# A change to a kernel

A Trainium2 kernel in raw Bass. Each change is traced through the code before it is run; then its result is given, and at the end why.

## The inputs

From the reference program:

~~~python
D_MODEL = 1024
BATCH = 1
SEQ = 2048
DEPTH = 1
CHUNK = 64
POOL_WIDTH = D_MODEL // 2
N_POOL_GROUPS = 4
POOL_GROUP = POOL_WIDTH // N_POOL_GROUPS
POOL_WINDOWS = (2, 4, 8, 16)
CONV_WIDTH = D_MODEL // 2
CONV_K = 3
N_BRANCHES = 2
N_EXPERTS = 64
TOP_K = 8
EXPERT_HIDDEN = 256
SHARED_HIDDEN = 256
ROUTED_SCALE = 2.5
ROW_BLOCK = 128
EPS = 1e-6
IN_COLS = POOL_WIDTH + 3 * CONV_WIDTH + N_BRANCHES * D_MODEL
kernel_name = "hybrid_pool_shortconv_moe_block"
_drawn_inputs = setup_inputs
def setup_inputs(seed: int = 0) -> dict:
    key = jax.random.key(seed)
    ks = jax.random.split(key, 24)
    f32 = jnp.float32
    nrm = lambda k, shape, fan_in: jax.random.normal(k, shape, f32) * (fan_in ** -0.5)
    d = D_MODEL
    return {
        "x": jax.random.normal(ks[0], (BATCH, SEQ, d), f32),
        "g_mix": 1.0 + 0.05 * jax.random.normal(ks[1], (d,), f32),
        "w_in": nrm(ks[2], (d, IN_COLS), d),
        "b_gate": 0.05 * jax.random.normal(ks[3], (N_BRANCHES * d,), f32),
        "w_pool_group": nrm(ks[4], (N_POOL_GROUPS, POOL_GROUP, POOL_GROUP), POOL_GROUP),
        "pool_scale": 1.0 + 0.1 * jax.random.normal(ks[5], (POOL_WIDTH,), f32),
        "w_pool_out": nrm(ks[6], (POOL_WIDTH, d), POOL_WIDTH),
        "conv_w": nrm(ks[7], (CONV_K, CONV_WIDTH), CONV_K),
        "w_conv_out": nrm(ks[8], (CONV_WIDTH, d), CONV_WIDTH),
        "w_o": nrm(ks[9], (d, d), d),
        "g_ffn": 1.0 + 0.05 * jax.random.normal(ks[10], (d,), f32),
        "w_router": nrm(ks[11], (d, N_EXPERTS), d),
        "router_bias": 0.01 * jax.random.normal(ks[12], (N_EXPERTS,), f32),
        "e_gate": nrm(ks[13], (N_EXPERTS, d, EXPERT_HIDDEN), d),
        "e_up": nrm(ks[14], (N_EXPERTS, d, EXPERT_HIDDEN), d),
        "e_down": nrm(ks[15], (N_EXPERTS, EXPERT_HIDDEN, d), EXPERT_HIDDEN),
        "s_gate": nrm(ks[16], (d, SHARED_HIDDEN), d),
        "s_up": nrm(ks[17], (d, SHARED_HIDDEN), d),
        "s_down": nrm(ks[18], (SHARED_HIDDEN, d), SHARED_HIDDEN),
        "g_final": 1.0 + 0.05 * jax.random.normal(ks[19], (d,), f32),
    }
def setup_inputs(seed=0):
    import zlib
    import numpy as np
    out = dict(_drawn_inputs(seed))
    spreads = {}
    factors = {}
    for name, (base, spread) in spreads.items():
        noise = np.random.default_rng([zlib.crc32(name.encode()), seed]).standard_normal(out[name].shape)
        drawn = base * np.exp(spread * noise) if base else spread * noise
        out[name] = __import__('jax').numpy.asarray(drawn.astype(out[name].dtype))
    for name, factor in factors.items():
        out[name] = (out[name] * factor).astype(out[name].dtype)
    return out
~~~

## The kernel

This version passes the check below. Parts that the changes do not touch are left out, as marked.

~~~python
from contextlib import ExitStack
from typing import NamedTuple
import numpy as np
import concourse.bass as bass
from concourse import mybir
F32 = mybir.dt.float32
F32R = mybir.dt.float32r
BF16 = mybir.dt.bfloat16
I32 = mybir.dt.int32
U32 = mybir.dt.uint32
ALU = mybir.AluOpType
ACT = mybir.ActivationFunctionType
AX = mybir.AxisListType
P = 128
D = 1024
S = 2048
KD = D // P
T = 512
NCH = S // T
TT = T // P
NT = S // P
G = 4
WINDOWS = (2, 4, 8, 16)
HALO = 16
MT = D // P
UNITS = 48
MERGE0, BACK0 = 4 * G, 4 * G + 3 * MT
NE = 64
TOPK = 8
H = 256
SCALE = 2.5
EPS = 1e-6
SHARED_BLOCKS = S // P
AHEAD = 6
NBMAX = S * TOPK // P + 2 * NE - 8
NB = NBMAX + AHEAD
NBT = (NB + P - 1) // P
LINE = 16
Q = 4
DQ = D // Q
TILES = 4
ROWS = S
LISTS = NE + 2
SHARED_LIST = NE + 1
PIECES = 6
# ... lines 46 to 49 left out
def wait(eng, sem, value):
    if isinstance(value, int) and value <= 0:
        return
    eng.wait_ge(sem, value)
def carry(eng, marks):
    eng.sem_inc(marks[eng.engine.name], 1)
def ds1(i):
    return bass.ds(i, 1)
def inverse_root(nc, pool, dst, src, minus_half):
    nc.gpsimd.tensor_scalar(dst, src, EPS, None, ALU.add)
    pool.drain()
    return nc.gpsimd.tensor_tensor(dst, dst, minus_half[:, :], ALU.pow)
def build(nc, x, units, wgroup, pool_scale, conv_w, b_gate, g_mix, g_ffn, g_final, w_router,
          router_bias, experts, inv_count, ident, tri, iotas, out):
    acc = nc.dram_tensor("acc", [S + P, D], F32, kind="Internal").ap()
    h2_dram = nc.dram_tensor("h2_dram", [S + P, D], F32, kind="Internal").ap()
    acc_odd = nc.dram_tensor("acc_odd", [S + P, D], F32, kind="Internal").ap()
    lists = nc.dram_tensor("lists", [LISTS * ROWS, 2], I32, kind="Internal").ap()
    with ExitStack() as ctx:
        def sem(name):
            return ctx.enter_context(nc.semaphore(name))
        marks = {n: sem(f"mark_{n}") for n in ("Pool", "PE", "DVE", "SP", "Activation")}
        table = ctx.enter_context(nc.sbuf_tensor("table", [1, 2 * NB + 2], I32))
        slots = Slots(ctx.enter_context(nc.sbuf_tensor("slot_quarters", [P, NBT * P, Q], I32)),
                      ctx.enter_context(nc.sbuf_tensor("slot_token", [P, NBT * P], F32)),
                      ctx.enter_context(nc.sbuf_tensor("slot_weight", [P, NBT * P], F32)))
        expert_raw = ctx.enter_context(nc.sbuf_tensor("expert_raw", [P, PIECES, D], F32))
        piece_in = [sem(f"piece_in{p}") for p in range(PIECES)]
        route(nc, sem, marks, table, slots, expert_raw, piece_in, experts, acc, acc_odd, h2_dram, lists, x, units,
              wgroup, pool_scale, conv_w, b_gate, g_mix, g_ffn, w_router, router_bias, inv_count, ident, tri, iotas)
        mixture(nc, sem, marks, table, slots, expert_raw, piece_in, (acc, acc_odd), h2_dram, experts, ident,
                g_final, out)
def route(nc, sem, marks, table, slots, expert_raw, piece_in, experts, acc, acc_odd, h2_dram, lists, x, units,
          wgroup, pool_scale, conv_w, b_gate, g_mix, g_ffn, w_router, router_bias, inv_count, ident_in, tri_in, iotas):
    x_tiles = x.rearrange("(n p) d -> n p d", p=P)
    acc_chunks = acc[0:S, :].rearrange("(c i p) d -> c p i d", p=P, i=TT)
    x_chunks = x.rearrange("(c i p) d -> c p i d", p=P, i=TT)
    h2_tiles = h2_dram.rearrange("(n p) d -> n p d", p=P)
    list_blocks = lists.rearrange("(b p) two -> b (p two)", p=P)
    with ExitStack() as ctx:
        def sb(name, shape, dt=F32):
            return ctx.enter_context(nc.sbuf_tensor(name, shape, dt))
        ident = sb("eye", [P, P])
# ... lines 93 to 101 left out
        cw = sb("cw", [P, G, 3])
        bg = sb("bg", [P, 2 * MT])
        icnt = expert_raw[:, 5, 0:G * HALO].rearrange("p (g t) -> p g t", g=G)
        wg = sb("wg", [P, G, P])
        wgh = sb("wgh", [P, G, P], F32R)
        wgl = sb("wgl", [P, G, P], F32R)
        raw = sb("raw", [P, 2, D])
        uh = [sb(f"uh{s}", [P, KD, P], F32R) for s in range(2)]
        ul = [sb(f"ul{s}", [P, KD, P], F32R) for s in range(2)]
        hh = sb("hh", [P, KD, T], F32R)
        hl = sb("hl", [P, KD, T], F32R)
        ah = sb("ah", [P, G, T], F32R)
        al = sb("al", [P, G, T], F32R)
# ... lines 115 to 121 left out
        x2 = sb("x2", [P, TT, D])
# ... lines 123 to 125 left out
        YCOL, YTAIL = TT + 1, TT + 2
# ... lines 127 to 159 left out
        blank = hot[:, 0:4, :].bitcast(I32).rearrange("p k (b two) -> p (k b) two", two=2)
        shared_list = hot[:, 4, 0:2 * (S // P)].bitcast(I32).rearrange("p (b two) -> p b two", two=2)
        nblk_i = bg[0:NE, 0:1].bitcast(I32)
        nblk = bg[0:NE, 1:2]
        bend = bg[0:NE, 2:3]
        over = h2t[0:NE, :, :].rearrange("e k t -> e (k t)")[:, 0:NB]
        eid_f = raw[0:1, 1, NBT * P:NBT * P + NB]
        block_no, row_f, past = (bg[:, 8 + k * NBT:8 + (k + 1) * NBT] for k in range(3))
        first_f = cv[0:1, 0:NB]
        end_i = bg[0:NE, 3:4].bitcast(I32)
        odd = bg[0:NE, 4:5]
        spread = h2t[:, KD - Q:KD, :]
        row_i = sb("row_i", [P, NBT], I32)
        block_list = raw[:, 0, 0:NBT * 2 * P].bitcast(I32).rearrange("p (t w) -> p t w", t=NBT)
        block_tok = raw[:, 1, 0:NBT * P].rearrange("p (t w) -> p t w", t=NBT)
        part_i = sb("part_i", [P, 1], I32)
        quarter = sb("quarter", [P, 1])
        banks = [ctx.enter_context(nc.psum_tensor(f"bank{b}", [P, 512], F32)) for b in range(4)]
        ps_t = ctx.enter_context(nc.psum_tensor("ps_t", [P, 2, 512], F32))
        proj = [ps_t[:, 0, :], ps_t[:, 1, :]]
        ps_t8 = ps_t[:, :, :].rearrange("p b (k t) -> p (b k) t", t=P)
        ps_a = ctx.enter_context(nc.psum_tensor("ps_a", [P, 512], F32))
        ps_b = ctx.enter_context(nc.psum_tensor("ps_b", [P, 512], F32))
        const_in = sem("const_in")
# ... lines 184 to 189 left out
        raw_in = [sem("raw_in0"), sem("raw_in1")]
        unit_hi = sem("unit_hi")
# ... lines 192 to 195 left out
        acc_out = sem("acc_out")
        h2_out = sem("h2_out")
# ... lines 198 to 219 left out
        x2_added = sem("x2_added")
# ... lines 221 to 237 left out
        rows_ready = sem("rows_ready")
        block_in = [sem(f"block_in{t}") for t in range(NBT)]
        tok_float = sem("tok_float")
        tok_turned = sem("tok_turned")
        tok_ready = sem("tok_ready")
        tok_spread = sem("tok_spread")
        NCONST = 16 * 12
        SETS = 16 * (10 + S // P + 1)
        TAIL_HALVES = [(0, 0), (1, 0), (2, 0), (0, 1), (1, 1), (2, 1), (3, 0), (3, 1)]
        def first_turned(i, half):
            bank = (proj[half] if i % 2 == 0 else banks[half][:, :])
            return bank.rearrange("p (k t) -> p k t", t=P)
        def tail_unit(w):
            if w < 2:
                return tuple(u[w][:, :, :].rearrange("p (a b) n -> p a (b n)", a=2) for u in (uh, ul))
            if w < 6:
                return tuple(t[:, 2 * (w - 2):2 * (w - 1), :] for t in (hh, hl))
            return tuple(t[:, 2 * (w - 6):2 * (w - 5), :] for t in (ah, al))
        block = ctx.enter_context(nc.Block())
        @block.sync
        def _(sp):
            def load_unit(k, s, c):
                sp.wait_ge(unit_ready, k + (c * UNITS - 1))
                sp.dma_start(raw[:, s, :], units[ds1(k % UNITS)].rearrange("a p f -> p (a f)")
                             ).then_inc(raw_in[s], 16)
            def load_units(c, lo, hi):
                with sp.Fori(0, (hi - lo) // 2) as i:
                    for s in range(2):
                        load_unit(i * 2 + (lo + s), s, c)
            for i in range(2):
                sp.dma_start(x2[:, i:i + 1, :], x_chunks[0][:, i:i + 1, :]).then_inc(first_in[i], 16)
                if i == 0:
                    sp.dma_start(gmix[:, :], g_mix).then_inc(gmix_in, 16)
            sp.dma_start(ident[:, :], ident_in).then_inc(ident_in_sb, 16)
            sp.dma_start(x2[:, 2:TT, :], x_chunks[0][:, 2:TT, :]).then_inc(res_in, 16)
            for k in range(2):
                sp.dma_start(raw[:, k, :], units[k]).then_inc(raw_in[k], 16)
            for dst, src in ((wg, wgroup), (icnt, inv_count), (pscale[:, 0:G], pool_scale), (cw, conv_w),
                             (bg, b_gate), (tri, tri_in), (iota_j, iotas[2, 0:NE, :]),
                             (iota_e, iotas[1, :, 0:NE]),
                             (gffn, g_ffn), (wr, w_router), (rbias, router_bias)):
                sp.dma_start(dst[tuple(slice(None) for _ in src.shape)], src).then_inc(const_in, 16)
            sp.dma_start(ones[:, :], iotas[0, :, 0:P]).then_inc(const_in, 16)
            load_units(0, 2, UNITS)
            with sp.Fori(0, NCH - 1) as b:
                c = b + 1
                load_units(c, 0, 6)
                sp.wait_ge(x2_added, c * 8 + 4)
                sp.dma_start(acc_chunks[ds1(b)].rearrange("a p i d -> p (a i) d"),
                             x2[:, :, :]).then_inc(acc_out, 16)
                load_units(c, 6, BACK0)
                sp.wait_ge(acc_out, c * 16)
                carry(sp, marks)
                sp.wait_ge(y_normed, c * TT)
                carry(sp, marks)
                sp.dma_start(x2[:, :, :], x_chunks[ds1(c)].rearrange("a p i d -> p (a i) d")
                             ).then_inc(res_in, 16)
                load_units(c, BACK0, UNITS)
            sp.wait_ge(x_normed, NCH * TT + 1)
            carry(sp, marks)
            sp.wait_ge(x_in[1], 16 * (NCH * TT // 2 - 1))
            carry(sp, marks)
            sp.wait_ge(branches_read, NCH * MT + 1)
            for p in range(PIECES):
                sp.dma_start(expert_raw[:, p, :], experts[0][:, p, :]).then_inc(piece_in[p], 16)
            sp.wait_ge(x2_added, NCH * 8 + 4)
            sp.dma_start(acc_chunks[NCH - 1], x2[:, :, :]).then_inc(acc_out, 16)
            sp.wait_ge(acc_out, NCH * 16)
        @block.gpsimd
        def _(pool):
            def x_load(n, s):
                pool.wait_ge(x_turned, n - 1)
                carry(pool, marks)
                pool.dma_start(xin[s][:, :], x_tiles[ds1(n % NT)].rearrange("a p d -> p (a d)")
                               ).then_inc(x_in[s], 16)
            def x_norm(n, col):
                pool.wait_ge(x_mean, n + 1)
                carry(pool, marks)
                inverse_root(nc, pool, rstd[:, col:col + 1], mean[:, col:col + 1], minus_half
                             ).then_inc(x_rstd, 1)
            def y_norm(n, col=YCOL):
                pool.wait_ge(y_mean, n + 1)
                carry(pool, marks)
                inverse_root(nc, pool, rstd[:, col:col + 1], mean[:, col:col + 1],
                             minus_half).then_inc(y_rstd, 1)
# ... lines 323 to 359 left out
            def prep(c):
                for i in range(TT):
                    x_norm(c * TT + (TT + 1 + i), i + 1)
                    x_load(c * TT + (TT + 2 + i), i % 2)
            prep(0)
            pool.wait_ge(dram_set, SETS)
            pool.wait_ge(list_out, 16)
            pool.wait_ge(h2_out, 16)
            carry(pool, marks)
            def routed(before):
# ... lines 370 to 380 left out
            def tail_scatter(q):
                scatter(n + q, tail_dest[:, q, :], tail_pay[:, q, :, :])
            def tail_norm(q):
                col = slice(YTAIL + q, YTAIL + q + 1)
                pool.wait_ge(y_eps, q + 1)
                nc.gpsimd.tensor_tensor(rstd[:, col], mean[:, col], minus_half[:, :], ALU.pow).then_inc(y_rstd, 1)
            for q in range(3):
                tail_norm(q)
            tail_scatter(0)
            tail_norm(3)
            for q in range(1, TT):
                tail_scatter(q)
            pool.wait_ge(list_out, 16 * TOPK * NT + 16)
            for s in range(2):
                pool.wait_ge(x_in[s], 16 * (NCH * TT // 2 - 1))
            carry(pool, marks)
            pool.wait_ge(rows_ready, 1)
            carry(pool, marks)
            for t in range(NBT):
                w = min(P, NB - t * P)
                nc.gpsimd.indirect_dma_start(
                    block_list[0:w, t, :], None, list_blocks,
                    bass.IndirectOffsetOnAxis(ap=row_i[0:w, t:t + 1], axis=0)).then_inc(block_in[t], 16)
        @block.tensor
        def _(pe):
            def three(out_, sh, sl, vh, vl, first, last):
                nc.tensor.matmul(out_, sl, vh, start=first, stop=False)
                nc.tensor.matmul(out_, sh, vl, start=False, stop=False)
                return nc.tensor.matmul(out_, sh, vh, start=False, stop=last)
            def unit(u, k, out_):
# ... lines 411 to 585 left out
            pe.wait_ge(tab_a, 1)
            nc.tensor.matmul(banks[0][0:NE, 0:1], over[:, 0:NE], nblk[:, :], start=True, stop=True).then_inc(tab_b, 1)
            pe.wait_ge(tab_c, 1)
            for t in range(NBT):
                w = min(P, NB - t * P)
                for k, weight in ((0, ones[0:NE, 0:1]), (1, nblk[:, 0:1])):
                    last = nc.tensor.matmul(banks[3][0:w, k * NBT + t:k * NBT + t + 1],
                                            over[:, t * P:t * P + w], weight, start=True, stop=True)
            last.then_inc(cols_summed, 1)
            nc.tensor.matmul(banks[1][0:1, 0:NB], ones[0:NE, 0:1], over[:, :], start=True, stop=True)
            nc.tensor.matmul(banks[2][0:1, 0:NB], nblk[:, 0:1], over[:, :], start=True, stop=True
                             ).then_inc(tab_d, 1)
            pe.wait_ge(tok_float, 1)
            for t in range(NBT):
                w = min(P, NB - t * P)
                pe.wait_ge(block_in[t], 16)
                nc.tensor.transpose(proj[0][:, t * P:t * P + w], block_tok[0:w, t, :], ident[0:w, 0:w])
                last = nc.tensor.transpose(proj[1][:, t * P:t * P + w],
                                           block_list[0:w, t, :].bitcast(F32).rearrange(
                                               "b (p two) -> b p two", two=2)[:, :, 1], ident[0:w, 0:w])
            last.then_inc(tok_turned, 1)
            pe.wait_ge(tok_ready, 1)
            for g in range(Q):
                last = nc.tensor.matmul(banks[g][:, 0:NB], spread[:, g, :], slots.token[:, 0:NB],
                                        start=True, stop=True)
            last.then_inc(tok_spread, 1)
        @block.scalar
        def _(act):
            def copy(dst, src, **kw):
                return nc.scalar.activation(dst, src, ACT.Copy, **kw)
            def split_hi(u, k):
                s = k % 2
                if isinstance(u, int):
                    act.wait_ge(raw_in[s], 16 * (u // 2 + 1))
                wait(act, unit_done, u - 1)
                copy(uh[s][:, :, :].rearrange("p k n -> p (k n)"), raw[:, s, :]).then_inc(unit_hi, 1)
            def split_next(base, k):
                u = base + k + 2
                if not isinstance(u, int):
                    act.wait_ge(raw_in[k % 2], 8 * base + 16 * (k // 2 + 2))
                split_hi(u, k)
            def square(src, col, signal):
                act.drain()
                nc.scalar.activation(junk[:, :], src, ACT.Square, scale=float(D) ** -0.5,
                                     accum_out=mean[:, col]).then_inc(signal, 1)
            def x_high(n, tok):
                act.wait_ge(x_turned, n + 1)
                copy(hh[:, :, tok], ps_t8[:, :, :]).then_inc(x_hi, 1)
            def y_square(i, added, col=YCOL):
                act.wait_ge(x2_added, added)
# ... lines 636 to 639 left out
            def y_copy(n):
# ... lines 641 to 645 left out
                act.dma_start(h2_tiles[n] if isinstance(n, int) else
                              h2_tiles[ds1(n)].rearrange("a p d -> p (a d)"),
                              h2[:, :]).then_inc(h2_out, 16)
            def score(n):
                act.wait_ge(logits_done, n + 2)
                act.wait_ge(masked, n + 1)
                nc.scalar.activation(sc[:, :], banks[2][:, 0:NE], ACT.Sigmoid).then_inc(scored, 1)
            def a_high(c, g):
                act.wait_ge(mixed_done, c * G + g + 1)
                copy(ah[:, g, :], ps_a[:, :], scale=pscale[:, g:g + 1]).then_inc(a_hi, 1)
            def front(c, before=None):
                base = c * UNITS
# ... lines 658 to 723 left out
            act.wait_ge(const_in, NCONST)
            copy(wgh[:, :, :], wg[:, :, :]).then_inc(grp_hi, 1)
            act.wait_ge(rows_made, 1)
            act.dma_start(h2_dram[S:S + P, :], h2[:, :]).then_inc(h2_out, 16)
            act.wait_ge(x_in[0], 16)
            carry(act, marks)
# ... lines 730 to 736 left out
            c = NCH - 1
            n = c * TT
            u = c * UNITS + BACK0
            act.wait_ge(unit_done, u)
            for w in range(2, 8):
                act.wait_ge(raw_in[w % 2], 16 * ((u + w) // 2 + 1))
                copy(tail_unit(w)[0], raw[:, w % 2, :].rearrange("p (a n) -> p a n", a=2)
                     ).then_inc(unit_hi, 1)
            def tail_square(q):
                g = TAIL_HALVES.index((q, 1))
                y_square(q, c * 8 + TT + g + 1, YTAIL + q)
            tail_square(0)
            tail_square(1)
# ... lines 750 to 758 left out
            score(n + 3)
            act.wait_ge(h2_out, 16 * NT + 16)
        @block.vector
        def _(dve):
            V = nc.vector
            def split_lo(u, k):
                s = k % 2
                dve.wait_ge(unit_hi, u + 1)
                V.tensor_tensor(ul[s][:, :, :].rearrange("p k n -> p (k n)"), raw[:, s, :],
                                uh[s][:, :, :].rearrange("p k n -> p (k n)"), ALU.subtract
                                ).then_inc(unit_ready, 1)
            def x_scale(n, src, s, col):
                dve.wait_ge(x_rstd, n + 1)
                V.scalar_tensor_tensor(out=xin[s][:, :], in0=src, scalar=rstd[:, col],
                                       in1=gmix[:, :], op0=ALU.mult, op1=ALU.mult
                                       ).then_inc(x_normed, 1)
            def x_low(n, tok):
                dve.wait_ge(x_hi, n + 1)
                V.tensor_tensor(hl[:, :, tok], ps_t8[:, :, :], hh[:, :, tok], ALU.subtract
                                ).then_inc(x_split, 1)
            def y_scale(i, n, col=YCOL):
                dve.wait_ge(y_rstd, n + 1)
                dve.wait_ge(h2_out, n * 16 + 16)
                src = x2[:, i, :] if isinstance(i, int) else x2[:, ds1(i), :].rearrange(
                    "p a d -> p (a d)")
# ... lines 784 to 810 left out
            def a_low(c, g):
                dve.wait_ge(a_hi, c * G + g + 1)
                V.scalar_tensor_tensor(out=al[:, g, :], in0=ps_a[:, :], scalar=pscale[:, g:g + 1],
                                       in1=ah[:, g, :], op0=ALU.mult, op1=ALU.subtract
                                       ).then_inc(a_split, 1)
# ... lines 816 to 982 left out
            n = c * TT
            sums = [proj[0], proj[1], ps_a[:, :], ps_b[:, :]]
            dve.wait_ge(res_in, NCH * 16)
            def low(w):
                dve.wait_ge(unit_hi, c * UNITS + BACK0 + w + 1)
                hi_, lo_ = tail_unit(w)
                V.tensor_tensor(lo_, raw[:, w % 2, :].rearrange("p (a n) -> p a n", a=2), hi_,
                                ALU.subtract).then_inc(unit_ready, 1)
            def add_half(g):
                i, h = TAIL_HALVES[g]
                dve.wait_ge(half_done, g + 1)
                part = x2[:, i, h * (D // 2):(h + 1) * (D // 2)]
                V.tensor_tensor(part, part, sums[g % 4], ALU.add).then_inc(x2_added, 1)
            def tail_scale(q):
                col = slice(YTAIL + q, YTAIL + q + 1)
                dve.wait_ge(y_mean, n + q + 1)
                V.tensor_scalar(mean[:, col], mean[:, col], EPS, None, ALU.add).then_inc(y_eps, 1)
                y_scale(q, n + q, YTAIL + q)
            def tail_choose(q):
                choose(n + q, tail_pay[:, q, :, :], False)
            def tail_place(q):
                place(n + q, tail_dest[:, q, :])
# ... lines 1005 to 1058 left out
            dve.drain()
            V.tensor_tensor(row_f, row_f, past, ALU.add)
            dve.drain()
            V.tensor_scalar(row_i[:, :], row_f, float(LISTS * ROWS // P - 1), None, ALU.min
                            ).then_inc(rows_ready, 1)
            dve.wait_ge(tab_d, 1)
            eid_ps, first_ps = banks[1][0:1, 0:NB], banks[2][0:1, 0:NB]
            V.tensor_copy(table[:, 0:NB], eid_ps)
            V.tensor_scalar(eid_f[:, :], eid_ps, 1.0, None, ALU.add)
            V.tensor_tensor(first_f[:, :], first_ps, iota_j[0:1, :], ALU.is_equal)
            V.tensor_scalar(over[0:1, :], eid_ps, NE - 0.5, None, ALU.is_lt)
            V.tensor_copy(table[:, 2 * NB:2 * NB + 1], first_ps[:, NB - 1:NB])
            dve.drain()
# ... lines 1072 to 1077 left out
            for g in range(Q):
                V.tensor_copy(spread[:, g, :].rearrange("p (q t) -> p q t", q=Q),
                              ident[:, None, g * (P // Q):(g + 1) * (P // Q)].to_broadcast([P, Q, P // Q]))
            for t in range(NBT):
                w = min(P, NB - t * P)
                dve.wait_ge(block_in[t], 16)
                last = V.tensor_copy(block_tok[0:w, t, :], block_list[0:w, t, :].rearrange(
                    "b (p two) -> b p two", two=2)[:, :, 0])
            last.then_inc(tok_float, 1)
            dve.wait_ge(tok_turned, 1)
            V.tensor_copy(slots.token[:, 0:NB], proj[0][:, 0:NB]).then_inc(tok_ready, 1)
            V.tensor_copy(slots.weight[:, 0:NB], proj[1][:, 0:NB])
            dve.wait_ge(tok_spread, 1)
            for g in range(Q):
                V.tensor_scalar(slots.quarters[:, 0:NB, g], banks[g][:, 0:NB], float(Q), quarter[:, 0:1],
                                ALU.mult, ALU.add)
            dve.drain()
def mixture(nc, sem, marks, table, slots, raw, piece_in, accs, h2_dram, experts, ident_in, g_final, out):
    acc_tiles = [a.rearrange("(n p) d -> n p d", p=P) for a in accs]
    out_tiles = out.rearrange("(n p) d -> n p d", p=P)
    h2_quarters = h2_dram.rearrange("r (q d) -> (r q) d", q=Q)
    KP = KD // 2
    PQ = P // Q
    with ExitStack() as ctx:
        def sb(name, shape, dt=F32):
            return ctx.enter_context(nc.sbuf_tensor(name, shape, dt))
        ident = sb("eye2", [P, P])
        wh = sb("expert_hi", [P, 2 * PIECES, D], F32R)
        wl = sb("expert_lo", [P, 2 * PIECES, D], F32R)
        xs = [sb(f"xs{s}", [P, D]) for s in range(2)]
        xt = [sb(f"xt{s}", [P, D]) for s in range(2)]
        xh = [sb(f"xh{s}", [P, KD, P], F32R) for s in range(2)]
        xl = [sb(f"xl{s}", [P, KD, P], F32R) for s in range(2)]
        sg = sb("sg", [P, H])
        hid = sb("hid", [P, H])
        hth = [sb(f"hth{s}", [P, 2, P], F32R) for s in range(2)]
        htl = [sb(f"htl{s}", [P, 2, P], F32R) for s in range(2)]
        y = [sb(f"y{s}", [P, D]) for s in range(2)]
        tile_acc = [y[0], y[1], raw[:, 0, :], raw[:, 1, :]]
        tile_odd = [raw[:, 2 + k, :] for k in range(TILES)]
        gfin = sb("gfin", [P, D])
        junk = sb("junk2", [P, D], BF16)
        gidx = [sb(f"gidx{s}", [P, Q], I32) for s in range(2)]
        sidx = [sb(f"sidx{s}", [P, 1], I32) for s in range(2)]
        mean = sb("mean2", [P, 2])
        rstd = sb("rstd2", [P, 2])
        minus_half = sb("minus_half2", [P, 1])
        ps_gu = [ctx.enter_context(nc.psum_tensor(f"ps_gu{s}", [P, 512], F32)) for s in range(2)]
        ps_h = ctx.enter_context(nc.psum_tensor("ps_h", [P, 2, P], F32))
        ps_y = [ctx.enter_context(nc.psum_tensor(f"ps_y{s}", [P, D], F32)) for s in range(2)]
        ident_ready = sem("ident_ready")
        gfin_in = sem("gfin_in")
        piece_hi = sem("piece_hi")
        piece_ready = sem("piece_ready")
        idx_ready = sem("idx_ready")
        xs_in = [sem(f"xs_in{s}") for s in range(2)]
        xs_turned = sem("xs_turned")
        xs_hi = sem("xs_hi")
        xs_split = sem("xs_split")
        gu_done = sem("gu_done")
        gate_sig = sem("gate_sig")
        hid_ready = sem("hid_ready")
# ... lines 1140 to 1153 left out
        def pairs(eng):
            return eng.value_load(table[0:1, 2 * NB + 1:2 * NB + 2], min_val=NE,
                                  max_val=NBMAX // 2)
        def expert_of(eng, j):
            at = slice(j, j + 1) if isinstance(j, int) else ds1(j)
            return eng.value_load(table[0:1, at], min_val=0, max_val=NE)
        def opened(eng, j):
            at = slice(j + NB, j + NB + 1) if isinstance(j, int) else bass.ds(j + NB, 1)
            return eng.value_load(table[0:1, at], min_val=0, max_val=NE)
        @block.sync
        def _(sp):
            def load_expert(e):
                for p in range(PIECES):
                    wait(sp, piece_ready, (e - 1) * PIECES + p + 1)
                    src = experts[e] if isinstance(e, int) else experts[ds1(e % (NE + 1))].rearrange(
                        "a p f d -> p (a f) d")
                    sp.dma_start(raw[:, p, :], src[:, p, :]).then_inc(piece_in[p], 16)
            sp.dma_start(ident[:, :], ident_in).then_inc(ident_ready, 16)
            load_expert(1)
            sp.dma_start(gfin[:, :], g_final).then_inc(gfin_in, 16)
            load_expert(2)
            n = pairs(sp)
            with sp.Fori(0, n) as i:
                for d in (1, 2):
                    e = opened(sp, i * 2 + d)
                    with sp.If(e > 0):
                        load_expert(e + 1)
            for p in range(PIECES):
                sp.wait_ge(piece_in[p], 16 * (NE + 2))
            for s in range(2):
                sp.wait_ge(y_out[s], n * 16 + 16)
            carry(sp, marks)
            def load_tile(t):
                k = t % TILES
                if t >= TILES:
                    sp.wait_ge(tile_out[k], t // TILES * 16)
                sp.dma_start(tile_acc[k][:, :], acc_tiles[0][t]).then_inc(tile_in[k], 16)
                sp.dma_start(tile_odd[k], acc_tiles[1][t]).then_inc(tile_in[k], 16)
            for t in range(TILES):
                load_tile(t)
            for t in range(TILES, NT):
                load_tile(t)
        @block.gpsimd
        def _(pool):
            def gather(s, **bound):
                for g in range(Q):
                    nc.gpsimd.indirect_dma_start(
                        xs[s][:, g * DQ:(g + 1) * DQ], None, h2_quarters,
                        bass.IndirectOffsetOnAxis(ap=gidx[s][:, g:g + 1], axis=0), **bound
                        ).then_inc(xs_in[s], 16)
            def gather_routed(s):
                gather(s, bounds_check=S * Q - 1, oob_is_err=False)
            def scatter(s):
                nc.gpsimd.indirect_dma_start(
                    accs[s], bass.IndirectOffsetOnAxis(ap=sidx[s][:, 0:1], axis=0), y[s][:, :], None,
                    bounds_check=S - 1, oob_is_err=False, compute_op=ALU.add).then_inc(y_out[s], 16)
            nc.gpsimd.memset(minus_half[:, :], -0.5)
            for j in range(6):
                if j == 2:
                    for s in range(2):
                        pool.dma_start(y[s][:, 0:P], h2_dram[S:S + P, 0:P]).then_inc(y_out[s], 16)
                pool.wait_ge(idx_ready, j + 1)
                if j >= 2:
                    pool.wait_ge(xs_turned, j - 1)
                    gather_routed(j % 2)
                else:
                    gather(j % 2)
            n = pairs(pool)
            def add_rows(b, s, landed):
                pool.wait_ge(y_ready, b + 3)
                pool.wait_ge(y_out[s], landed)
                carry(pool, marks)
                scatter(s)
            def fetch_rows(j, s):
                pool.wait_ge(idx_ready, j + 1)
                pool.wait_ge(xs_turned, j - 1)
                carry(pool, marks)
                gather_routed(s)
            with pool.Fori(0, n) as i:
                for s in range(2):
                    fetch_rows(i * 2 + (s + 6), s)
                    add_rows(i * 2 + s, s, i * 16 + 16)
            def finish(t):
                s, k = t % 2, t % TILES
                pool.wait_ge(z_mean, t + 1)
                carry(pool, marks)
                inverse_root(nc, pool, rstd[:, s:s + 1], mean[:, s:s + 1], minus_half
                             ).then_inc(z_rstd, 1)
                pool.wait_ge(z_normed, t + 1)
                carry(pool, marks)
                pool.dma_start(out_tiles[t], tile_acc[k][:, :]).then_inc(tile_out[k], 16)
            for t in range(NT):
                finish(t)
            for k in range(TILES):
                pool.wait_ge(tile_out[k], NT // TILES * 16)
        @block.tensor
        def _(pe):
            def three(out_, sh, sl, vh, vl, first, last):
                nc.tensor.matmul(out_, sl, vh, start=first, stop=False)
                nc.tensor.matmul(out_, sh, vl, start=False, stop=False)
                return nc.tensor.matmul(out_, sh, vh, start=False, stop=last)
# ... lines 1255 to 1317 left out
        def _(act):
            def copy(dst, src, **kw):
                return nc.scalar.activation(dst, src, ACT.Copy, **kw)
            def pieces_hi(e, lo, hi, j):
                if lo < KP:
                    wait(act, gu_done, j)
                if hi > KP:
                    act.wait_ge(down_done, j + 1)
                for p in range(lo, hi):
                    act.wait_ge(piece_in[p], (e + 1) * 16)
                    at = (e % 2) * PIECES + p
                    dst = wh[:, at, :] if isinstance(at, int) else wh[:, ds1(at), :].rearrange(
                        "q a f -> q (a f)")
                    copy(dst, raw[:, p, :]).then_inc(piece_hi, 1)
            def x_high(j, s):
                act.wait_ge(xs_turned, j + 1)
                wait(act, gu_done, j - 1)
                copy(xh[s][:, :, :].rearrange("p k t -> p (k t)"), xt[s][:, :]).then_inc(xs_hi, 1)
            def gate_sigmoid(j, s):
                act.wait_ge(gu_done, j + 1)
                wait(act, hid_ready, j)
                nc.scalar.activation(sg[:, :], ps_gu[s][:, 0:H], ACT.Sigmoid).then_inc(gate_sig, 1)
            def hidden_high(j, s):
                act.wait_ge(hid_turned, j + 1)
                act.wait_ge(down_done, j)
                copy(hth[s][:, :, :], ps_h[:, :, :]).then_inc(hid_hi, 1)
            def output(j, s, added):
                act.wait_ge(down_done, j + 2)
                act.wait_ge(y_out[s], added)
                copy(sidx[s][:, :], slots.token[:, ds1(j)])
                copy(y[s][:, :], ps_y[s][:, :], scale=slots.weight[:, ds1(j)]).then_inc(y_ready, 1)
            act.sem_inc(y_ready, 2)
            pieces_hi(0, 0, PIECES, 0)
            x_high(0, 0)
            x_high(1, 1)
            gate_sigmoid(0, 0)
            x_high(2, 0)
            pieces_hi(1, 0, 3, 0)
            n = pairs(act)
            def turn(j, s, added=None):
                gate_sigmoid(j, s)
# ... lines 1359 to 1403 left out
        def _(dve):
            V = nc.vector
            def pieces_lo(e, lo, hi):
                for p in range(lo, hi):
                    dve.wait_ge(piece_hi, e * PIECES + (p + 1))
                    at = (e % 2) * PIECES + p
                    h_, l_ = (w[:, at, :] if isinstance(at, int) else w[:, ds1(at), :].rearrange(
                        "q a f -> q (a f)") for w in (wh, wl))
                    V.tensor_tensor(l_, raw[:, p, :], h_, ALU.subtract).then_inc(piece_ready, 1)
            def x_turn(j, s, filled, signal=xs_in):
                dve.wait_ge(signal[s], filled)
                V.transpose(xt[s][:, :].rearrange("p (k g t) -> p g k t", k=KD, g=Q),
                            xs[s][:, :].rearrange("p (g k t) -> p g k t", g=Q, k=KD)).then_inc(xs_turned, 1)
            def x_index(j, s):
                at = slots.quarters[:, j, :] if isinstance(j, int) else slots.quarters[
                    :, ds1(j), :].rearrange("p a q -> p (a q)")
                V.tensor_copy(gidx[s][:, :], at).then_inc(idx_ready, 1)
            def x_low(j, s):
                dve.wait_ge(xs_hi, j + 1)
                V.tensor_tensor(xl[s][:, :, :].rearrange("p k t -> p (k t)"), xt[s][:, :],
                                xh[s][:, :, :].rearrange("p k t -> p (k t)"), ALU.subtract
                                ).then_inc(xs_split, 1)
# ... lines 1426 to 1430 left out
                V.tensor_tensor(hid[:, :], hid[:, :], ps_gu[s][:, H:2 * H], ALU.mult
                                ).then_inc(hid_ready, 1)
            def hidden_low(j, s):
                dve.wait_ge(hid_hi, j + 1)
                V.tensor_tensor(htl[s][:, :, :], ps_h[:, :, :], hth[s][:, :, :], ALU.subtract
                                ).then_inc(hid_split, 1)
            x_index(0, 0)
            x_index(1, 1)
            pieces_lo(0, 0, PIECES)
            x_turn(0, 0, 64)
            x_index(2, 0)
            x_low(0, 0)
            x_turn(1, 1, 64)
            x_index(3, 1)
            x_low(1, 1)
            x_turn(2, 0, 128)
            x_index(4, 0)
            hidden(0, 0)
            x_low(2, 0)
# ... lines 1450 to 1508 left out
    rows = lambda v: np.ascontiguousarray(np.broadcast_to(v.reshape(1, -1), (P, v.size)))
    slices = lambda w: w.reshape(-1, P, w.shape[1]).transpose(1, 0, 2)
    def column(w, m):
        return slices(w)[:, :, m * P:(m + 1) * P]
    w_in = a["w_in"]
    o = [0, G, 2 * G, 3 * G, 4 * G, 4 * G + MT]
    units = []
# ... lines 1516 to 1524 left out
    units = np.stack([u.reshape(P, D) for u in units])
    def quarters(w):
        return w.reshape(Q, KD, P // Q, w.shape[1]).transpose(0, 2, 1, 3).reshape(P, KD, w.shape[1])
    def expert(gate, up, down):
        gu = np.concatenate([quarters(gate), quarters(up)], axis=2).reshape(P, KD // 2, D)
        return np.concatenate([gu, slices(down)], axis=1)
    experts = np.empty((NE + 1, P, PIECES, D), np.float32)
    experts[NE] = expert(a["s_gate"], a["s_up"], a["s_down"])
    for e in range(NE):
        experts[e] = expert(a["e_gate"][e], a["e_up"][e], a["e_down"][e])
# ... lines 1535 to 1557 left out
def kernel(**inputs):
# ... lines 1559 to 1562 left out
    args = {n: nc.dram_tensor(n, v.shape, mybir.dt.from_np(v.dtype), kind="ExternalInput").ap()
            for n, v in arrays.items()}
    out = nc.dram_tensor("out", (S, D), F32, kind="ExternalOutput").ap()
# ... lines 1566 to 1569 left out
~~~

## The check

Each version is built for the chip and then run in the instruction-level simulator with its race detector on. The run must end, and the outputs must be finite and agree with the reference within bounds. A version can fail by a data race, a semaphore race, a deadlock, NaN or inf, wrong values, a read of memory that it has not written, or a refusal by the build. The simulator fills memory that was never written with NaN and refuses most reads of bytes that still belong to an earlier tile.

## Change 1, to the kernel above

~~~diff
--- before.py
+++ after.py
@@ -74,12 +74,15 @@
                       ctx.enter_context(nc.sbuf_tensor("slot_token", [P, NBT * P], F32)),
                       ctx.enter_context(nc.sbuf_tensor("slot_weight", [P, NBT * P], F32)))
         expert_raw = ctx.enter_context(nc.sbuf_tensor("expert_raw", [P, PIECES, D], F32))
+        rows = [ctx.enter_context(nc.sbuf_tensor(f"rows{s}", [P, D], F32)) for s in range(2)]
+        gidx = [ctx.enter_context(nc.sbuf_tensor(f"gidx{s}", [P, Q], I32)) for s in range(2)]
         piece_in = [sem(f"piece_in{p}") for p in range(PIECES)]
-        route(nc, sem, marks, table, slots, expert_raw, piece_in, experts, acc, acc_odd, h2_dram, lists, x, units,
+        xs_in = [sem(f"xs_in{s}") for s in range(2)]
+        route(nc, sem, marks, table, slots, expert_raw, piece_in, rows, gidx, xs_in, experts, acc, acc_odd, h2_dram, lists, x, units,
               wgroup, pool_scale, conv_w, b_gate, g_mix, g_ffn, w_router, router_bias, inv_count, ident, tri, iotas)
-        mixture(nc, sem, marks, table, slots, expert_raw, piece_in, (acc, acc_odd), h2_dram, experts, ident,
+        mixture(nc, sem, marks, table, slots, expert_raw, piece_in, rows, gidx, xs_in, (acc, acc_odd), h2_dram, experts, ident,
                 g_final, out)
-def route(nc, sem, marks, table, slots, expert_raw, piece_in, experts, acc, acc_odd, h2_dram, lists, x, units,
+def route(nc, sem, marks, table, slots, expert_raw, piece_in, raw, gidx, xs_in, experts, acc, acc_odd, h2_dram, lists, x, units,
           wgroup, pool_scale, conv_w, b_gate, g_mix, g_ffn, w_router, router_bias, inv_count, ident_in, tri_in, iotas):
     x_tiles = x.rearrange("(n p) d -> n p d", p=P)
     acc_chunks = acc[0:S, :].rearrange("(c i p) d -> c p i d", p=P, i=TT)
@@ -105,7 +108,6 @@
         wg = sb("wg", [P, G, P])
         wgh = sb("wgh", [P, G, P], F32R)
         wgl = sb("wgl", [P, G, P], F32R)
-        raw = sb("raw", [P, 2, D])
         uh = [sb(f"uh{s}", [P, KD, P], F32R) for s in range(2)]
         ul = [sb(f"ul{s}", [P, KD, P], F32R) for s in range(2)]
         hh = sb("hh", [P, KD, T], F32R)
@@ -163,17 +165,18 @@
         nblk = bg[0:NE, 1:2]
         bend = bg[0:NE, 2:3]
         over = h2t[0:NE, :, :].rearrange("e k t -> e (k t)")[:, 0:NB]
-        eid_f = raw[0:1, 1, NBT * P:NBT * P + NB]
+        eid_f = x2[0:1, 2, 0:NB]
         block_no, row_f, past = (bg[:, 8 + k * NBT:8 + (k + 1) * NBT] for k in range(3))
         first_f = cv[0:1, 0:NB]
         end_i = bg[0:NE, 3:4].bitcast(I32)
         odd = bg[0:NE, 4:5]
         spread = h2t[:, KD - Q:KD, :]
         row_i = sb("row_i", [P, NBT], I32)
-        block_list = raw[:, 0, 0:NBT * 2 * P].bitcast(I32).rearrange("p (t w) -> p t w", t=NBT)
-        block_tok = raw[:, 1, 0:NBT * P].rearrange("p (t w) -> p t w", t=NBT)
+        block_list = x2[:, 0, 0:NBT * 2 * P].bitcast(I32).rearrange("p (t w) -> p t w", t=NBT)
+        block_tok = x2[:, 1, 0:NBT * P].rearrange("p (t w) -> p t w", t=NBT)
         part_i = sb("part_i", [P, 1], I32)
         quarter = sb("quarter", [P, 1])
+        h2_quarters = h2_dram.rearrange("r (q d) -> (r q) d", q=Q)
         banks = [ctx.enter_context(nc.psum_tensor(f"bank{b}", [P, 512], F32)) for b in range(4)]
         ps_t = ctx.enter_context(nc.psum_tensor("ps_t", [P, 2, 512], F32))
         proj = [ps_t[:, 0, :], ps_t[:, 1, :]]
@@ -241,6 +244,8 @@
         tok_turned = sem("tok_turned")
         tok_ready = sem("tok_ready")
         tok_spread = sem("tok_spread")
+        first_spread = sem("first_spread")
+        first_index = sem("first_index")
         NCONST = 16 * 12
         SETS = 16 * (10 + S // P + 1)
         TAIL_HALVES = [(0, 0), (1, 0), (2, 0), (0, 1), (1, 1), (2, 1), (3, 0), (3, 1)]
@@ -258,7 +263,7 @@
         def _(sp):
             def load_unit(k, s, c):
                 sp.wait_ge(unit_ready, k + (c * UNITS - 1))
-                sp.dma_start(raw[:, s, :], units[ds1(k % UNITS)].rearrange("a p f -> p (a f)")
+                sp.dma_start(raw[s][:, :], units[ds1(k % UNITS)].rearrange("a p f -> p (a f)")
                              ).then_inc(raw_in[s], 16)
             def load_units(c, lo, hi):
                 with sp.Fori(0, (hi - lo) // 2) as i:
@@ -271,7 +276,7 @@
             sp.dma_start(ident[:, :], ident_in).then_inc(ident_in_sb, 16)
             sp.dma_start(x2[:, 2:TT, :], x_chunks[0][:, 2:TT, :]).then_inc(res_in, 16)
             for k in range(2):
-                sp.dma_start(raw[:, k, :], units[k]).then_inc(raw_in[k], 16)
+                sp.dma_start(raw[k][:, :], units[k]).then_inc(raw_in[k], 16)
             for dst, src in ((wg, wgroup), (icnt, inv_count), (pscale[:, 0:G], pool_scale), (cw, conv_w),
                              (bg, b_gate), (tri, tri_in), (iota_j, iotas[2, 0:NE, :]),
                              (iota_e, iotas[1, :, 0:NE]),
@@ -394,6 +399,8 @@
             for s in range(2):
                 pool.wait_ge(x_in[s], 16 * (NCH * TT // 2 - 1))
             carry(pool, marks)
+            pool.wait_ge(acc_out, NCH * 16)
+            carry(pool, marks)
             pool.wait_ge(rows_ready, 1)
             carry(pool, marks)
             for t in range(NBT):
@@ -401,6 +408,14 @@
                 nc.gpsimd.indirect_dma_start(
                     block_list[0:w, t, :], None, list_blocks,
                     bass.IndirectOffsetOnAxis(ap=row_i[0:w, t:t + 1], axis=0)).then_inc(block_in[t], 16)
+            pool.wait_ge(h2_out, 16 * NT + 16)
+            carry(pool, marks)
+            pool.wait_ge(first_index, 1)
+            carry(pool, marks)
+            for g in range(Q):
+                nc.gpsimd.indirect_dma_start(
+                    raw[0][:, g * D // Q:(g + 1) * D // Q], None, h2_quarters,
+                    bass.IndirectOffsetOnAxis(ap=gidx[0][:, g:g + 1], axis=0)).then_inc(xs_in[0], 16)
         @block.tensor
         def _(pe):
             def three(out_, sh, sl, vh, vl, first, last):
@@ -595,16 +610,24 @@
             nc.tensor.matmul(banks[1][0:1, 0:NB], ones[0:NE, 0:1], over[:, :], start=True, stop=True)
             nc.tensor.matmul(banks[2][0:1, 0:NB], nblk[:, 0:1], over[:, :], start=True, stop=True
                              ).then_inc(tab_d, 1)
-            pe.wait_ge(tok_float, 1)
             for t in range(NBT):
                 w = min(P, NB - t * P)
+                pe.wait_ge(tok_float, t + 1)
                 pe.wait_ge(block_in[t], 16)
-                nc.tensor.transpose(proj[0][:, t * P:t * P + w], block_tok[0:w, t, :], ident[0:w, 0:w])
-                last = nc.tensor.transpose(proj[1][:, t * P:t * P + w],
-                                           block_list[0:w, t, :].bitcast(F32).rearrange(
-                                               "b (p two) -> b p two", two=2)[:, :, 1], ident[0:w, 0:w])
-            last.then_inc(tok_turned, 1)
-            pe.wait_ge(tok_ready, 1)
+                nc.tensor.transpose(proj[0][:, t * P:t * P + w], block_tok[0:w, t, :], ident[0:w, 0:w]
+                                    ).then_inc(tok_turned, 1)
+                if t == 0:
+                    pe.wait_ge(tok_ready, 1)
+                    first_index_ps = ps_a[:, 0:2 * Q].rearrange("p (j g) -> p g j", g=Q)
+                    for g in range(Q):
+                        last = nc.tensor.matmul(first_index_ps[:, g, :], spread[:, g, :], slots.token[:, 0:2],
+                                                start=True, stop=True)
+                    last.then_inc(first_spread, 1)
+                nc.tensor.transpose(proj[1][:, t * P:t * P + w],
+                                    block_list[0:w, t, :].bitcast(F32).rearrange(
+                                        "b (p two) -> b p two", two=2)[:, :, 1], ident[0:w, 0:w]
+                                    ).then_inc(tok_turned, 1)
+            pe.wait_ge(tok_ready, NBT)
             for g in range(Q):
                 last = nc.tensor.matmul(banks[g][:, 0:NB], spread[:, g, :], slots.token[:, 0:NB],
                                         start=True, stop=True)
@@ -618,7 +641,7 @@
                 if isinstance(u, int):
                     act.wait_ge(raw_in[s], 16 * (u // 2 + 1))
                 wait(act, unit_done, u - 1)
-                copy(uh[s][:, :, :].rearrange("p k n -> p (k n)"), raw[:, s, :]).then_inc(unit_hi, 1)
+                copy(uh[s][:, :, :].rearrange("p k n -> p (k n)"), raw[s][:, :]).then_inc(unit_hi, 1)
             def split_next(base, k):
                 u = base + k + 2
                 if not isinstance(u, int):
@@ -740,7 +763,7 @@
             act.wait_ge(unit_done, u)
             for w in range(2, 8):
                 act.wait_ge(raw_in[w % 2], 16 * ((u + w) // 2 + 1))
-                copy(tail_unit(w)[0], raw[:, w % 2, :].rearrange("p (a n) -> p a n", a=2)
+                copy(tail_unit(w)[0], raw[w % 2][:, :].rearrange("p (a n) -> p a n", a=2)
                      ).then_inc(unit_hi, 1)
             def tail_square(q):
                 g = TAIL_HALVES.index((q, 1))
@@ -764,7 +787,7 @@
             def split_lo(u, k):
                 s = k % 2
                 dve.wait_ge(unit_hi, u + 1)
-                V.tensor_tensor(ul[s][:, :, :].rearrange("p k n -> p (k n)"), raw[:, s, :],
+                V.tensor_tensor(ul[s][:, :, :].rearrange("p k n -> p (k n)"), raw[s][:, :],
                                 uh[s][:, :, :].rearrange("p k n -> p (k n)"), ALU.subtract
                                 ).then_inc(unit_ready, 1)
             def x_scale(n, src, s, col):
@@ -986,7 +1009,7 @@
             def low(w):
                 dve.wait_ge(unit_hi, c * UNITS + BACK0 + w + 1)
                 hi_, lo_ = tail_unit(w)
-                V.tensor_tensor(lo_, raw[:, w % 2, :].rearrange("p (a n) -> p a n", a=2), hi_,
+                V.tensor_tensor(lo_, raw[w % 2][:, :].rearrange("p (a n) -> p a n", a=2), hi_,
                                 ALU.subtract).then_inc(unit_ready, 1)
             def add_half(g):
                 i, h = TAIL_HALVES[g]
@@ -1081,18 +1104,24 @@
             for t in range(NBT):
                 w = min(P, NB - t * P)
                 dve.wait_ge(block_in[t], 16)
-                last = V.tensor_copy(block_tok[0:w, t, :], block_list[0:w, t, :].rearrange(
-                    "b (p two) -> b p two", two=2)[:, :, 0])
-            last.then_inc(tok_float, 1)
-            dve.wait_ge(tok_turned, 1)
-            V.tensor_copy(slots.token[:, 0:NB], proj[0][:, 0:NB]).then_inc(tok_ready, 1)
+                V.tensor_copy(block_tok[0:w, t, :], block_list[0:w, t, :].rearrange(
+                    "b (p two) -> b p two", two=2)[:, :, 0]).then_inc(tok_float, 1)
+                dve.wait_ge(tok_turned, 2 * t + 1)
+                V.tensor_copy(slots.token[:, t * P:t * P + w], proj[0][:, t * P:t * P + w]).then_inc(tok_ready, 1)
+                if t == 0:
+                    dve.wait_ge(first_spread, 1)
+                    for j in range(2):
+                        last = V.tensor_scalar(gidx[j][:, :], ps_a[:, j * Q:(j + 1) * Q], float(Q), quarter[:, 0:1],
+                                               ALU.mult, ALU.add)
+                    last.then_inc(first_index, 1)
+            dve.wait_ge(tok_turned, 2 * NBT)
             V.tensor_copy(slots.weight[:, 0:NB], proj[1][:, 0:NB])
             dve.wait_ge(tok_spread, 1)
             for g in range(Q):
                 V.tensor_scalar(slots.quarters[:, 0:NB, g], banks[g][:, 0:NB], float(Q), quarter[:, 0:1],
                                 ALU.mult, ALU.add)
             dve.drain()
-def mixture(nc, sem, marks, table, slots, raw, piece_in, accs, h2_dram, experts, ident_in, g_final, out):
+def mixture(nc, sem, marks, table, slots, raw, piece_in, xs, gidx, xs_in, accs, h2_dram, experts, ident_in, g_final, out):
     acc_tiles = [a.rearrange("(n p) d -> n p d", p=P) for a in accs]
     out_tiles = out.rearrange("(n p) d -> n p d", p=P)
     h2_quarters = h2_dram.rearrange("r (q d) -> (r q) d", q=Q)
@@ -1104,7 +1133,6 @@
         ident = sb("eye2", [P, P])
         wh = sb("expert_hi", [P, 2 * PIECES, D], F32R)
         wl = sb("expert_lo", [P, 2 * PIECES, D], F32R)
-        xs = [sb(f"xs{s}", [P, D]) for s in range(2)]
         xt = [sb(f"xt{s}", [P, D]) for s in range(2)]
         xh = [sb(f"xh{s}", [P, KD, P], F32R) for s in range(2)]
         xl = [sb(f"xl{s}", [P, KD, P], F32R) for s in range(2)]
@@ -1117,7 +1145,6 @@
         tile_odd = [raw[:, 2 + k, :] for k in range(TILES)]
         gfin = sb("gfin", [P, D])
         junk = sb("junk2", [P, D], BF16)
-        gidx = [sb(f"gidx{s}", [P, Q], I32) for s in range(2)]
         sidx = [sb(f"sidx{s}", [P, 1], I32) for s in range(2)]
         mean = sb("mean2", [P, 2])
         rstd = sb("rstd2", [P, 2])
@@ -1130,7 +1157,6 @@
         piece_hi = sem("piece_hi")
         piece_ready = sem("piece_ready")
         idx_ready = sem("idx_ready")
-        xs_in = [sem(f"xs_in{s}") for s in range(2)]
         xs_turned = sem("xs_turned")
         xs_hi = sem("xs_hi")
         xs_split = sem("xs_split")
@@ -1208,7 +1234,7 @@
                     accs[s], bass.IndirectOffsetOnAxis(ap=sidx[s][:, 0:1], axis=0), y[s][:, :], None,
                     bounds_check=S - 1, oob_is_err=False, compute_op=ALU.add).then_inc(y_out[s], 16)
             nc.gpsimd.memset(minus_half[:, :], -0.5)
-            for j in range(6):
+            for j in range(1, 6):
                 if j == 2:
                     for s in range(2):
                         pool.dma_start(y[s][:, 0:P], h2_dram[S:S + P, 0:P]).then_inc(y_out[s], 16)
@@ -1347,8 +1373,9 @@
                 copy(sidx[s][:, :], slots.token[:, ds1(j)])
                 copy(y[s][:, :], ps_y[s][:, :], scale=slots.weight[:, ds1(j)]).then_inc(y_ready, 1)
             act.sem_inc(y_ready, 2)
-            pieces_hi(0, 0, PIECES, 0)
+            pieces_hi(0, 0, 1, 0)
             x_high(0, 0)
+            pieces_hi(0, 1, PIECES, 0)
             x_high(1, 1)
             gate_sigmoid(0, 0)
             x_high(2, 0)
@@ -1434,12 +1461,12 @@
                 dve.wait_ge(hid_hi, j + 1)
                 V.tensor_tensor(htl[s][:, :, :], ps_h[:, :, :], hth[s][:, :, :], ALU.subtract
                                 ).then_inc(hid_split, 1)
-            x_index(0, 0)
-            x_index(1, 1)
-            pieces_lo(0, 0, PIECES)
+            dve.sem_inc(idx_ready, 2)
             x_turn(0, 0, 64)
             x_index(2, 0)
+            pieces_lo(0, 0, 1)
             x_low(0, 0)
+            pieces_lo(0, 1, PIECES)
             x_turn(1, 1, 64)
             x_index(3, 1)
             x_low(1, 1)
~~~

### Trace

1. Hunks in order.
   - `build`: `rows0/1` [P, D] F32, `gidx0/1` [P, 4] I32 and `xs_in` move to outer scope and are passed down.
   - `route`: `raw` [P,2,D] goes, and `raw[s]` is now `rows{s}`.
   - `eid_f` moves to `x2[0:1, 2, 0:NB]`, `block_list` to `x2[:, 0]`, `block_tok` to `x2[:, 1]`. `h2_quarters` is added.
   - Semaphores `first_spread` and `first_index` are added.
   - SP unit loads are renamed.
   - Pool: new wait `acc_out` NCH*16 before the list gathers, then waits on `h2_out` and `first_index`, then four gathers into `raw[0]` on `xs_in[0]`.
   - PE: per-t `tok_float`/`tok_turned`, early matmuls into `ps_a`, wait `tok_ready` NBT.
   - ACT and DVE unit splits are renamed.
   - DVE: per-t copies, `gidx[j]` from `ps_a`.
   - `mixture`: local `xs`, `gidx`, `xs_in` go; Pool starts at j=1; ACT splits `pieces_hi(0)`; DVE starts with `sem_inc(idx_ready, 2)` and reorders.

2. Constants. NBMAX = 128 + 128 - 8 = 248, NB = 254, NBT = 2, widths w = 128 and 126. `block_list` takes 512 of the 1024 floats in x2 tile 0, `block_tok` 256 in tile 1, `eid_f` 254 in tile 2, partition 0. They are disjoint. Space: `raw` 8 KiB equals two rows of 4 KiB, and `xs` was already 8 KiB in `mixture`; `route` grows only by the small `gidx` pair.

3. PE and DVE handshake, t=0. DVE copies block_tok, `tok_float`=1. PE transposes into `proj[0]`, `tok_turned`=1, then waits `tok_ready` 1. DVE copies token columns 0:128, `tok_ready`=1. PE issues four matmuls into `ps_a`, `first_spread`=1, and transposes into `proj[1]`, `tok_turned`=2. DVE waits `first_spread`, writes both `gidx`, `first_index`=1.
   t=1: `tok_float`=2, `proj[0]` columns 128:254, `tok_turned`=3, DVE copy, `tok_ready`=2, `proj[1]`, `tok_turned`=4. DVE waits 2*NBT = 4 and PE waits 2. No cycle, and each semaphore has one incrementing engine.

4. Do PE writes and DVE reads meet in a bank? While PE writes `proj[1]`, DVE reads `ps_a` or `proj[0]`, all separate banks. PE writes `proj[0]` for t=1 only after `tok_float` 2, which DVE raises after its t=0 copy. `ps_a` was last read by DVE in `add_half`, before `tok_ready`, for which PE waits. Closed by `pe.wait_ge(tok_ready, 1)`.

5. Layout of the early index. `"p (j g) -> p g j"` puts group g of block j at column j*4+g; DVE reads `ps_a[:, j*Q:(j+1)*Q]`, in order g. Each matmul has start=True; the Trainium skill's PSUM page says that this clears bits over the bank and leaves data, and none of these four accumulates, so all eight columns survive. The scale and `quarter` match the later `slots.quarters` formula. `spread` is written by DVE before the first `tok_float`.

6. Early row gather. Are h2 rows complete? Pool waits `h2_out` 16*NT+16 = 272, the same total ACT waits at its end. Are readers of `raw[0]` finished? ACT copies w=6 and raises `unit_hi`; DVE `low(6)` reads after that, and DVE later raises `first_index`. `gidx[0]` is written before that increment too. Four DMAs bring `xs_in[0]` to 64, the value `x_turn(0, 0, 64)` expects. Closed.

7. `mixture` start. Pool j=1 waits `idx_ready` 2, met by `dve.sem_inc(idx_ready, 2)`; `gidx[1]` came from `route`. `x_index(2, 0)` overwrites `gidx[0]` only after `x_turn(0, 0, 64)`, so the early gather has finished reading it. j=2 waits 3, which `x_index(2, 0)` supplies, and `xs_turned` 1. Pool's two `y_out` copies at j == 2 still run.

8. ACT: `pieces_hi(0, 0, 1, 0)` has hi=1, not above KP=4, so no `down_done` wait. The second call waits `down_done` 1, as the single call did before. DVE `pieces_lo(0, 0, 1)` needs `piece_hi` 1, `x_low(0)` needs `xs_hi` 1, and the rest follow `x_high(0, 0)`. ACT's `x_high(0)` needs `xs_turned` 1, which DVE now raises first. No cycle among the printed waits.

9. Lifetime of `x2`. SP waits `x2_added` NCH*8+4 = 36 and starts `sp.dma_start(acc_chunks[NCH - 1], x2[:, :, :])`. It reads all four x2 tiles, partition 0 included, and its end is known only through `acc_out` 64. Who waits for that before writing x2 again?
   - `block_list`: Pool waits `acc_out` NCH*16 directly before its gathers. Ordered.
   - `block_tok`: DVE writes after `block_in[t]`, raised by those gathers. Ordered through Pool.
   - `eid_f`: DVE runs `V.tensor_scalar(eid_f[:, :], eid_ps, 1.0, None, ALU.add)` after `dve.wait_ge(tab_d, 1)`, before any `block_in` wait.

10. Does `tab_d` bring `acc_out` with it? It comes from PE matmuls on `over` and `nblk`, behind `tab_a` and `tab_c`. The printed waits on `acc_out` 64 are SP's last line and Pool's new one. SP signals nothing after its wait. Pool's signals after its wait are `block_in` and `xs_in`; DVE takes `block_in` only after `eid_f` is written. `rows_ready` goes from DVE to Pool, the wrong direction. The `carry` after Pool's wait increments a mark; no printed DVE line waits on one.

11. Could DVE's place after its own adds protect it? It orders the adds before the DMA through `x2_added`, and says nothing of the DMA's reads. The DMA reads 2 MiB while DVE goes on with the tail. By the skill's DMA page the completion semaphore is the ordering available. So the write to `x2[0:1, 2, 0:254]` and the DMA read of the same bytes have no printed edge. The old `eid_f` lay in `raw`, which this DMA never touches, so the old code needed none.

12. The deciding DVE stretches are partly left out (after `tail_place`, and six lines after the first table drain). A wait on `acc_out` in the former would close this; nothing printed shows one. Indices otherwise agree, and the later reads of `eid_f` are in the left-out lines.

13. Weighing. The handshake, bank use, gather lifetimes and `mixture` prologue close. One fault remains: DVE's `eid_f` write against SP's final store of x2, unordered on every schedule even if the store usually finishes earlier. The race detector is expected to report that pair; values would probably still be right. The forecast is a data race, with doubt only for the lines left out.

Verdict before the run: it fails with a data race (chance of passing: 23 in 100).

### Result

The version failed with a data race.

~~~text
RaceCondition: Single-core race (core 0)
WRITE(x2) without proper synchronization with prior op READ(x2) that updates acc_out to 64, but this WRITE only waited on acc_out >= 48. The prior op is SDMA packets on HWDGE queue of SP (qSPDynamicHW) engines 0,1,2,3,4,5,6,7,8,9,10,11,12,13,14,15 (#221 on engine 0).
Prior Instruction I-241 :  SP DMACopy wait:S[x2_added]>=36 out=[dt.float32@acc_set+1572864:[[1024, 128], [131072, 4], [1, 1024]]] in=[dt.float32@x2_set:[[4096, 128], [1024, 4], [1, 1024]]] queue=qSPDynamicHW mode=Copy oob_is_err=True cce_op=AluOpType.bypass single_packet=False ant_dge_precooked=True  update:S[acc_out]+=16
Current Instruction I-5918 : DVE TensorScalarPtr out=[dt.float32@x2_set+2048:[[4096, 1], [1, 254]]] in=[dt.float32@bank1_set:[[512, 1], [1, 254]], 1] op0=AluOpType.add reverse0=False op1=AluOpType.bypass reverse1=False apply_transpose=False is_tensor_scalar_addr=False is_scalar_tensor_tensor=False is_tensor_tensor_scan=False negate_second_output=False 
  Fil
~~~

## Trying a fix

Steps 9 to 11 found it: the WRITE, I-5918, is DVE's `eid_f` add, at partition 0, byte offset-element 2048 of x2; I-241 is SP's final store, whose completion makes `acc_out` 64. DVE held only 48. It needs its own wait for NCH*16 there.

~~~diff
--- before.py
+++ after.py
@@ -1088,4 +1088,5 @@
             eid_ps, first_ps = banks[1][0:1, 0:NB], banks[2][0:1, 0:NB]
             V.tensor_copy(table[:, 0:NB], eid_ps)
+            dve.wait_ge(acc_out, NCH * 16)
             V.tensor_scalar(eid_f[:, :], eid_ps, 1.0, None, ALU.add)
             V.tensor_tensor(first_f[:, :], first_ps, iota_j[0:1, :], ALU.is_equal)
~~~

Four stores of 16 make 64, so the wait covers the whole read of x2 before `eid_f` is written. `block_list` and `block_tok` are already behind Pool's wait. The new risk is a cycle: the store needs `x2_added` 36, which DVE raises earlier, and the message lists the store as a prior op, so its gates likely open without `eid_f`. A fault in left-out lines or the early gather could still show. Chance of passing: 88 in 100.

The patched version passed the check.

The run confirms that the added wait on `acc_out` removes the reported pair and closes no cycle; the patched version was not run on a chip. It cures the fault: DVE now starts the `eid_f` write after the store's full count. Given up is the overlap of that store with this write and DVE's later work. Another place to mend is the view: `eid_f` could lie in a buffer that the store does not read. The try's "byte offset-element 2048" mixes units: the `+2048` counts elements, byte 8192 of the partition. The forecast's "likely" for the store's gates rests partly on left-out lines.

## Why change 1 failed

The rule that decides the case is the race detector's, and the Trainium skill's DMA page agrees: the landing of a DMA is known by the full count of its completion semaphore, so here the engine that reuses the bytes needs a path from that count. Before the change `eid_f` lay in `raw`, which SP's last store does not read, so no such path was needed.

A chip has no other ordering here either. If the store were still reading, columns 0 to 253 of `acc` row 1792 could receive expert numbers; not run, and likely rare, as the store starts earlier.

The trace in hindsight. The forecast of the trace was right. Steps 9 and 10 decided it, and they hold. Step 12 left open a DVE wait in unprinted lines; the message's `acc_out >= 48` settles that there was none for 64 before the write. The trace named no second fault, and the run of the patched version shows none: the handshake, early gather and `mixture` start that steps 3 to 8 closed stand unchanged in it.

To carry over. When scratch views are moved onto a buffer that an outgoing DMA still reads, check each view's first writer separately for a path from that DMA's full completion count; a wait on another engine protects only the writes that follow its later signals.
